# A change to a kernel

A Trainium2 kernel in raw Bass for eight cores. Each change is traced through the code before it is run; then its result is given, and at the end why.

## The inputs

From the reference program:

~~~python
D_MODEL = 1024
BATCH = 8
SEQ = 2048
DEPTH = 1
DEC_BATCH = 128
DEC_SEQ = 8
D_MIX = D_MODEL
D_A = D_MIX // 2
D_B = D_MIX - D_A
H_A = 4
DK_A = D_A // H_A
DV_A = D_A // H_A
H_B = 4
DH_B = D_B // H_B
CMLP_CHUNK = 128
GLA_CHUNK = 64
D_FF = -(-8 * D_MODEL // (3 * 256)) * 256
N_IN = 4 * D_A + 2 * D_B
EPS = 1e-6
def setup_inputs(seed: int = 0) -> dict:
    key = jax.random.key(seed)
    ks = jax.random.split(key, 24)
    def nrm(k, shape, s):
        return s * jax.random.normal(k, shape, jnp.float32)
    return {
        "x_prompt": nrm(ks[0], (BATCH, SEQ, D_MODEL), 1.0),
        "x_sample": nrm(ks[1], (DEC_BATCH, DEC_SEQ, D_MODEL), 1.0),
        "state_hgrn": nrm(ks[2], (DEPTH, DEC_BATCH, H_A, DK_A, DV_A), 0.5),
        "c_prompt": nrm(ks[3], (BATCH, D_MODEL), 1.0),
        "c_sample": nrm(ks[4], (DEC_BATCH, D_MODEL), 1.0),
        "lb_logits": nrm(ks[5], (DEPTH + 1, D_A), 0.1),
        "w_ada": nrm(ks[6], (DEPTH, D_MODEL, 6 * D_MODEL), 0.3 * D_MODEL ** -0.5),
        "b_ada": nrm(ks[7], (DEPTH, 6 * D_MODEL), 0.1),
        "norm_pre_mix": 1.0 + nrm(ks[8], (DEPTH, D_MODEL), 0.1),
        "norm_post_mix": 1.0 + nrm(ks[9], (DEPTH, D_MODEL), 0.1),
        "w_in": nrm(ks[10], (DEPTH, D_MODEL, N_IN), D_MODEL ** -0.5),
        "gnorm_w": 1.0 + nrm(ks[11], (DEPTH, DV_A), 0.1),
        "ln_v_g": 1.0 + nrm(ks[12], (DEPTH, D_B), 0.1),
        "ln_v_b": nrm(ks[13], (DEPTH, D_B), 0.1),
        "w_spatial": nrm(ks[14], (DEPTH, H_B, CMLP_CHUNK, CMLP_CHUNK), CMLP_CHUNK ** -0.5),
        "b_spatial": 1.0 + nrm(ks[15], (DEPTH, H_B, CMLP_CHUNK), 0.1),
        "w_out": nrm(ks[16], (DEPTH, D_MIX, D_MODEL), D_MIX ** -0.5),
        "norm_pre_ffn": 1.0 + nrm(ks[17], (DEPTH, D_MODEL), 0.1),
        "norm_post_ffn": 1.0 + nrm(ks[18], (DEPTH, D_MODEL), 0.1),
        "w_gate": nrm(ks[19], (DEPTH, D_MODEL, D_FF), D_MODEL ** -0.5),
        "w_up": nrm(ks[20], (DEPTH, D_MODEL, D_FF), D_MODEL ** -0.5),
        "w_down": nrm(ks[21], (DEPTH, D_FF, D_MODEL), D_FF ** -0.5),
    }
~~~

## The kernel

This version passes the check below. Parts that the changes do not touch are left out, as marked.

~~~python
import numpy as np
from contextlib import ExitStack
import concourse.bass as bass
import concourse.mybir as mybir
from concourse.bass_utils import run_bass_kernel_spmd
F32 = mybir.dt.float32
BF16 = mybir.dt.bfloat16
AF = mybir.ActivationFunctionType
ALU = mybir.AluOpType
D = 1024
NCORES = 8
SEQ = 2048
# ... lines 13 to 21 left out
F_, Q_, I_, V_, G_, U_ = 0, 1, 2, 3, 4, 5
WCOL = [512, 0, 1024, 2560, 1536, 2048]
# ... lines 24 to 47 left out
class Events:
    def __init__(self, nc, es, name, keys, step=1):
# ... lines 50 to 52 left out
        self.value = {k: step * (i + 1) for i, k in enumerate(self.keys)}
        self.step = step
        self.n = 0
    def at(self, key):
        assert self.keys[self.n] == key, (self.name, self.keys[self.n], key)
        self.n += 1
        return self.sem, self.step
    def by(self, key):
        return self.sem, self.value[key]
    def all(self):
        return self.sem, self.step * len(self.keys)
# ... lines 64 to 72 left out
def pe_order():
# ... lines 74 to 123 left out
    for n, u in enumerate(REST):
        out += [("gu", u)] + AFTER_UNIT.get(n, [])
    for n, i in enumerate(DOWN[0]):
# ... lines 127 to 138 left out
def build_nc():
    nc = bass.Bass("TRN2", target_bir_lowering=False, dynamic_dma_scratch_size=8192)
    din = lambda n, s: nc.dram_tensor(n, s, F32, kind="ExternalInput").ap()
    dout = lambda n, s: nc.dram_tensor(n, s, F32, kind="ExternalOutput").ap()
# ... lines 143 to 152 left out
    win_v = w_in.rearrange("(kc p) n -> p kc n", p=128)
# ... lines 154 to 157 left out
    xbuf = {("x", i): n % 2 for n, i in enumerate(TO)}
    xbuf.update({("y", i): (n + 1) % 2 for n, i in enumerate(YO)})
    xseq = [("x", i) for i in TO] + [("y", i) for i in YO]
    with ExitStack() as es:
        T = lambda name, shape, dt: es.enter_context(nc.sbuf_tensor(name, shape, dt))
        Ev = lambda name, keys, step=1: Events(nc, es, name, keys, step)
        wI = T("wI", [128, 6, 8, 512], BF16)
# ... lines 165 to 178 left out
        oab = T("oab", [128, D], BF16); oabT = T("oabT", [128, 8, 128], BF16)
        xr = T("xr", [128, 2, D], F32)
        mt = T("mt", [128, D], F32)
        Sst = T("Sst", [128, 512], F32); Sbf = T("Sbf", [128, 512], BF16)
        junk = T("junk", [128, D], BF16)
        Gbc = T("Gbc", [128, 2, D], F32)
        lng = T("lng", [128, 512], F32); lnb = T("lnb", [128, 512], F32)
        Bias = T("Bias", [128, 2, 512], F32)
        wsT = T("wsT", [128, 2, 512], BF16)
        Gs = T("Gs", [128, 6, 8, 17], F32)
        ident = T("ident", [128, 128], F32); identb = T("identb", [128, 128], BF16)
        Mc = T("Mc", [128, 128], F32); Ms = T("Ms", [128, 128], F32)
        colv = T("colv", [128, 128], F32)
        selP = T("selP", [17, 128], F32); selS = T("selS", [17, 128], F32); Rep8 = T("Rep8", [8, 128], F32)
        Esel = T("Esel", [128, 17], F32)
        scT = T("scT", [128, 8, 17], BF16)
        onesb = T("onesb", [128, 1], BF16); nhalf = T("nhalf", [128, 4], F32)
        ABt = T("ABt", [128, 8], F32); AB = T("AB", [128, 12], F32); gnh = T("gnh", [128, 1], F32)
        rowsum = T("rowsum", [128, 4], F32)
        PK = T("PK", [128, 2, 4, 4, 4], F32)
        PLS = T("PLS", [128, 64], F32)
        sso = T("sso", [128, 4], F32); ro = T("ro", [128, 4], F32)
        ssm = T("ssm", [128, 1], F32); rm = T("rm", [128, 1], F32)
        bns = T("bns", [128, 6], F32); bna = T("bna", [128, 2], F32); rl = T("rl", [128, 1], F32)
        ssp = T("ssp", [128, 2, 4], F32); rp = T("rp", [128, 2, 4], F32)
        ssS = T("ssS", [128, 1], F32); rS = T("rS", [128, 1], F32)
        pp = [es.enter_context(nc.psum_tensor("pp%d" % k, [128, 1024], F32)) for k in range(4)]
        ppb = [t.bitcast(BF16) for t in pp]
        bank = lambda b: pp[b // 2][:, (b % 2) * 512:(b % 2 + 1) * 512]
        bankb = lambda b: ppb[b // 2][:, (b % 2) * 1024:(b % 2 + 1) * 1024]
        flat = lambda t: t[:].rearrange("p a b -> p (a b)")
        xr_f = flat(xr)
        csb = xr[0:17, 0, :]; cth = xr[0:17, 1, :]
        s0slot = [xr_f[:, k * 512:(k + 1) * 512] for k in range(4)]
        s0bf = [oab[:, k * 512:(k + 1) * 512] for k in range(2)]
        oabT_f = flat(oabT)
        ktm = [oabT_f[:, k * 512:(k + 1) * 512] for k in range(2)]
        oiT = mxb
        wsraw = mt[:, 0:512]; wtmp = mt[:, 512:1024]
        wr = oab[0:8, :].bitcast(F32)
        vecs_sb = tg[:, 0:128]; ones = gv[:, 0:128]
        hT1_f = hT[:, 1].rearrange("p k n -> p (k n)")
        xS_b = xS[:].bitcast(BF16)
        Gbc1_b = Gbc[:, 1, :].bitcast(BF16)
        ada_at = {2: wO[:, 0:4096], 3: wO[:, 4096:8192], 0: qk[1][:, 0:4096], 1: hT1_f}
        adq_at = [qk[1][:, 0:2048], qk[1][:, 2048:4096]] + [(xS_b, Gbc1_b)[n % 2] for n in range(14)]
        vS = xS_b.rearrange("p (a n) -> p a n", a=4)
        grow = [mt, mt, mt, xS]
        vx_f = vx[:].rearrange("p a b c -> p (a b c)")
        wd_at = [qk[1][:, j * D:(j + 1) * D] for j in range(5)] + [vx_f[:, j * D:(j + 1) * D] for j in range(9)] + [wO[:, j * D:(j + 1) * D] for j in range(8)]
        ring = [qk[0][:, k * D:(k + 1) * D] for k in range(5)] + [t[:].bitcast(BF16) for t in (vst, tb, fb)]
        tf = [Pb, Pi]
        wI_f = wI[:].rearrange("p a k n -> p (a k n)")
        actS = [t[:].bitcast(BF16) for t in (kb, gv, tg)]
        def act_at(j, part, c0, n):
            if part == 2:
                return actS[j // 8][:, (j % 8) * 128:(j % 8 + 1) * 128]
            return wI_f[:, j * 1024 + part * 512 + c0:j * 1024 + part * 512 + c0 + n]
        vtok = lambda i: vx[:, 0, i % 5, :] if i else vS[:, 0, :]
        sg = lambda i: vx[:, 1, i % 5, :] if i else vS[:, 1, :]
        uu = lambda i: vx[:, 2, i % 5, :] if i else vS[:, 2, :]
        vln = lambda i: vx[:, 3, i % 5, :] if i else vS[:, 3, :]
        buf_of = lambda g: (g - 1) % 2
        kb_of = lambda g, h: mxb if g == 1 and h % 2 == 1 else kb
        def kd_of(g, h, c0, n):
            return qkS[:, 512 + h * 128 + c0:512 + h * 128 + c0 + n] if g == 0 else qk[buf_of(g)][:, 3072 + h * 512 + c0:3072 + h * 512 + c0 + n]
        def qd_at(i, h):
            return (h * 4 + pos_of(i)) * 192
        def h_of(i, kc):
            return hS[:, kc, :] if i == 0 else hT[:, buf_of(group_of(i)), kc, pos_of(i) * 128:(pos_of(i) + 1) * 128]
        e_con = Ev("pool_const", ["ones", "ident", "Mc", "identb", "selP0", "selP", "selS", "Rep8", "onesb", "nhalf", "PK1", "S0", "vst"])
        e_suP = Ev("pe_setup", ["Ms", "Esel", "vecsT", "cT", "wsT", "rws", "rep", "biasS"])
        e_suA = Ev("act_setup", ["colv", "ABt", "cth", "scT", "ws"])
        e_suD = Ev("dve_setup", ["Ms", "Esel", "ABs", "AB0", "AB4", "AB8", "gnh", "c1", "c2", "ws0", "wr", "rs", "bias", "ws1", "biasS"])
        e_ada = Ev("pe_ada", [1, 0]); e_adq = Ev("pe_adq", QUARTERS)
        e_md = Ev("dve_mod", [(1, 0), (1, 1), (0, 0)])
        e_mq = Ev("dve_modq", [q + (k,) for q in QUARTERS for k in ((0,) if q[0] == 3 else (0, 1))])
        def md_done(sec):
            return e_md.by((0, 0)) if sec == 0 else e_md.by((1, 1)) if sec == 1 else e_mq.by((sec, 3, 0 if sec == 3 else 1))
        e_gr = Ev("pe_grow", range(4)); e_grc = Ev("act_grow", range(4)); e_gb = Ev("pe_gbc", range(4)); e_gbc = Ev("act_gbc", range(4))
# ... lines 259 to 266 stand in the diff
        slot_of = {b: n % NRING for n, b in enumerate(BLOCKS)}
        l_xa = [Ev("ld_xa%d" % t, GROUP_NORMS, 16) for t in range(4)]
        l_xS = Ev("ld_xS", ["S1"], 16)
        l_xr = [Ev("ld_xr%d" % k, [key for key in xseq if xbuf[key] == k], 16) for k in range(2)]
        s_x1 = [Ev("st_x1_%d" % k, [i for i in TO if xbuf["x", i] == k], 16) for k in range(2)]
        s_y = [Ev("st_y%d" % k, [i for i in YO if xbuf["y", i] == k], 16) for k in range(2)]
        x1_stored = lambda i: s_x1[xbuf["x", i]].by(i)
        l_s0 = [Ev("ld_s0_%d" % k, range(4), 16) for k in range(4)]
        s_ss = [Ev("st_ss%d" % k, range(4), 16) for k in range(4)]
        s_sp = Ev("st_sp", [0], 16)
        s_v = Ev("st_v", [16, 0], 16)
        NRM = ["0", "1", "2", "3", "S1", "A", "B", "C", "S2", "D"]
        SQ = [(p, t) for p in NRM for t in (range(1) if p in ("S1", "S2") else range(4))]
        e_sq = Ev("act_sq", SQ); e_pp = Ev("pool_prstd", NRM); e_xs = Ev("dve_xs", SQ)
        e_tS = Ev("pe_tS", made("tS")); e_gm = Ev("dve_gm", made("tS")); e_hS = Ev("pool_hS", made("tS"))
        e_pe = Ev("pool_eps", range(len(NRM) + 4 * len(TO)))
        TRC = made("trc")
        e_trc = Ev("pe_trc", TRC); e_h = Ev("act_h", TRC)
        e_zf = Ev("pe_zf", FG); e_th = Ev("act_th", FG); e_f = Ev("pool_f", FG); e_k = Ev("pool_k", FG); e_vo = Ev("act_vst", FG)
        e_P = Ev("dve_P", FG); e_PK = Ev("dve_PK", FG); e_Pi = Ev("dve_Pi", FG); e_p2 = Ev("pool_p2", [k for k in FG if k[0]])
        e_zq = Ev("pe_zq", FG); e_qd = Ev("dve_qd", FG); e_kd = Ev("pool_kd", FG); e_vz = Ev("pool_vz", [0])
        e_pl = Ev("dve_PL", [k for k in FG if k[0]])
        e_zi = Ev("pe_zi", TO); e_zv = Ev("pe_zv", TO); e_zu = Ev("pe_zu", TO); e_zg = Ev("pe_zg", TO)
        e_vt = Ev("act_vtok", TO); e_uu = Ev("act_uu", TO); e_tg = Ev("act_tg", TO); e_sg = Ev("dve_sg", TO)
        e_gv = Ev("act_gv", TO); e_bn1 = Ev("dve_bn1", TO); e_bn = Ev("dve_bn", TO); e_rl = Ev("pool_rl", TO); e_xn = Ev("dve_xn", TO)
        e_vl = Ev("pool_vln", TO); e_vr1 = Ev("dve_vr1", [16, 0]); e_vr = Ev("dve_vrow", [16, 0])
        e_kx = Ev("pool_kx", PT); e_kf = Ev("pool_kf", TO)
        e_sc = Ev("pe_sc", TO); e_scm = Ev("dve_scm", TO); e_kt = Ev("pe_kt", TO); e_kc = Ev("act_ktok", TO)
        e_spt = Ev("pe_spt", TO); e_mx = Ev("dve_mx", TO); e_ob = Ev("pool_ob", TO)
        e_ds = Ev("pe_ds", PT); e_st = Ev("dve_st", PT); e_sb = Ev("act_Sbf", PT)
        e_o = Ev("pe_o", TO); e_osq = Ev("act_osq", [(i, h) for i in TO for h in range(4)]); e_po = Ev("pool_ro", TO); e_on = Ev("dve_on", TO)
        e_tr = Ev("pe_tr", TO); e_oT = Ev("act_oabT", TO)
        e_s0b = Ev("act_s0bf", range(NSAMP)); e_oi = Ev("pe_oi", range(NSAMP)); e_km = Ev("dve_ktm", range(NSAMP))
        e_sds = Ev("pe_sds", range(NSAMP)); e_sn1 = Ev("dve_sn1", range(NSAMP)); e_sn2 = Ev("dve_sn2", range(NSAMP)); e_oic = Ev("act_oi", [0])
        e_wo = Ev("pe_out", TO); e_dn = Ev("pe_down", YO)
        xseq_n = [("m", i) for i in TO] + [("d", i) for i in YO]
        e_msq = Ev("act_msq", xseq_n)
        e_rm = Ev("pool_rm", xseq_n)
        e_mt = Ev("dve_mt", xseq_n)
        e_x1 = Ev("pool_x1", TO); e_y = Ev("pool_y", YO)
        e_gu = Ev("pe_gu", UNITS); e_si = Ev("act_silu", UNITS); e_ac = Ev("dve_act", UNITS)
        norm_before = lambda kind, i: xseq_n[xseq_n.index((kind, i)) - 1]
        last_unit = {}
        for u in UNITS:
            last_unit[u[0], u[1]] = u
        fills = {}
        bank_drain = {0: e_suD.by("Esel"), 1: e_suA.by("colv"), 2: e_suA.by("scT")}
        drains = {"ada": lambda k: e_md.by((k, 0)), "tS": lambda n, k: e_gm.by((n, k)), "trc": lambda p, c: e_h.by((p, c)),
                  "f": lambda g, h: e_th.by((g, h)), "q": lambda g, h: e_qd.by((g, h)),
                  "wsT": lambda: e_suA.by("ws"), "rws": lambda: e_suD.by("rs"), "rep": lambda: e_suD.by("ws1"), "biasS": lambda: e_suD.by("biasS"),
                  "zi": lambda i: e_vt.by(i), "zv": lambda i: e_gv.by(i), "zu": lambda i: e_uu.by(i), "zg": lambda i: e_sg.by(i),
                  "sc": lambda i: e_scm.by(i), "kt": lambda i: e_kc.by(i), "spt": lambda i: e_mx.by(i), "tr": lambda i: e_oT.by(i),
                  "ds": lambda i: e_st.by(i), "o": lambda i: e_on.by(i), "wo": lambda i: e_mt.by(("m", i)), "dn": lambda i: e_mt.by(("d", i)),
                  "gr": lambda n: e_grc.by(n), "gb": lambda n: e_gbc.by(n),
                  "adq": lambda sec, k: e_mq.by((sec, k, 0))}
        count = [0, 0, 0]
        wide = False
        for key in PE_ORDER:
            nm = key[0]
            if nm == "seq":
                j = key[1]
                fills[key] = ([4], [bank_drain.get(4)])
                if j == 0:
                    fills["oi"] = ([5], [bank_drain.get(5)])
                bank_drain[4] = e_sn2.by(j)
                bank_drain[5] = e_oic.by(0)
                continue
            if nm == "gu":
                u = key[1]
                if u == (1, 0, 0):
                    wide = True
                    count[0] += -count[0] % 8
                ring_n = 8 if wide else 4
                bs = [count[0] % ring_n, (count[0] + 1) % ring_n]
                count[0] += 2
                fills[key] = (bs, [bank_drain.get(b) for b in bs])
                bank_drain[bs[0]] = e_ac.by(u)
                bank_drain[bs[1]] = e_ac.by(u)
                continue
            if nm in ("wo", "gr", "gb"):
# ... lines 347 to 366 left out
        def pe_program(e):
# ... lines 368 to 386 left out
            def ada(sec):
                b = take("ada", sec)
                e.wait_ge(*l_ada[sec].all())
# ... lines 390 to 404 left out
            def by_head(kind, g, h, out):
                if g == 0:
                    for hh in range(4):
                        i_ = project(out[:, hh * 128:(hh + 1) * 128], lambda kc: wI[:, kind, kc, hh * 128:(hh + 1) * 128], lambda kc: hS[:, kc, :])
                    return i_
                return project(out, lambda kc: wI[:, kind, kc, h * 128:(h + 1) * 128], lambda kc: hT[:, buf_of(g), kc, :])
            def by_token(kind, i, out):
                return project(out, lambda kc: h_of(i, kc), lambda kc: wI[:, kind, kc, :])
# ... lines 413 to 477 left out
                for h in range(4):
                    i_ = e.matmul(out[:, h * 128:(h + 1) * 128], lhsT=ktm[j % 2][:, h * 128:(h + 1) * 128], rhs=vtok(0)[:, h * 128:(h + 1) * 128], start=True, stop=True)
                i_.then_inc(*e_sds.at(j))
            def mixed_transposes(i):
                take("tr", i)
                e.wait_ge(*e_on.by(i))
                e.wait_ge(*e_ob.by(i))
                for c in range(8):
                    i_ = e.transpose(out=bankb(b_of("tr", i))[:, c * 128:(c + 1) * 128], in_=oab[:, c * 128:(c + 1) * 128], identity=identb[:])
                i_.then_inc(*e_tr.at(i))
            def project_out(i):
                take("wo", i)
                e.wait_ge(*e_oT.by(i))
                if i == 1:
                    e.wait_ge(*l_wo.by(0))
                for half in range(2):
                    i_ = project(pp[3][:, half * 512:(half + 1) * 512], lambda kc: oabT[:, kc, :], lambda kc: wO[:, kc * D + half * 512:kc * D + (half + 1) * 512])
                i_.then_inc(*e_wo.at(i))
            def gate_rows(n):
                take("gr", n)
                e.wait_ge(*md_done(2 if n < 2 else 5))
                for c in range(8):
                    i_ = e.transpose(out=pp[3][0:17, c * 128:(c + 1) * 128], in_=Gs[:, 4 + n // 2, c, :], identity=ident[:])
                i_.then_inc(*e_gr.at(n))
            def gate_rows_spread(n):
                take("gb", n)
                e.wait_ge(*e_grc.by(n))
                for half in range(2):
                    i_ = e.matmul(pp[3][:, half * 512:(half + 1) * 512], lhsT=(selP if n % 2 == 0 else selS)[:], rhs=grow[n][0:17, half * 512:(half + 1) * 512], start=True, stop=True)
                i_.then_inc(*e_gb.at(n))
            def gate_up(u):
                sg_, j, part = u
                take("gu", u)
                n = 128 if part == 2 else 512
                if j == 0:
                    e.wait_ge(*(e_hS.by(("S2", 1)) if part == 2 else e_h.by(((("A", "B"), ("C", "D"))[sg_][part], 7))))
                src = lambda kc: hS[:, kc, :] if part == 2 else hT[:, part, kc, :]
                for k, w in enumerate(("gate", "up")):
                    blk = slot_of[sg_, j, w]
                    e.wait_ge(*l_blk[blk].by((sg_, j, w)))
                    i_ = project(bank(fills["gu", u][0][k])[:, 0:n], lambda kc: ring[blk][:, kc * 128:(kc + 1) * 128], src)
                i_.then_inc(*e_gu.at(u))
            def down(i):
                take("dn", i)
                pr = pp[fills["dn", i][0][0] // 2]
                sg_ = 0 if 1 <= i <= 8 else 1
                part = 2 if i == 0 else ((i - 1) // 4) % 2
                c0 = 0 if i == 0 else pos_of(i) * 128
                for half in range(2):
                    for j in range(NJ):
                        if half == 0 and i in (1, 9):
                            e.wait_ge(*l_wd[j // 2].all())
                            e.wait_ge(*e_ac.by(last_unit[sg_, j]))
                        i_ = e.matmul(pr[:, half * 512:(half + 1) * 512], lhsT=act_at(j, part, c0, 128), rhs=wd_at[j][:, half * 512:(half + 1) * 512], start=(j == 0), stop=(j == NJ - 1))
                i_.then_inc(*e_dn.at(i))
            for key in PE_ORDER:
                nm = key[0]
                if nm == "ada":
                    ada(key[1])
                elif nm == "adq":
                    quarter(key[1], key[2])
                elif nm == "tS":
                    out = take(*key)
                    e.wait_ge(*e_xs.by((key[1], 0)))
                    for c in range(4):
                        cc = key[2] * 4 + c
                        i_ = e.transpose(out=out[:, c * 128:(c + 1) * 128], in_=(xS if key[1] == "S1" else mt)[:, cc * 128:(cc + 1) * 128], identity=ident[:])
                    i_.then_inc(*e_tS.at(key[1:]))
                elif nm == "trc":
                    out = take(*key)
                    p, c = key[1:]
                    for t in range(4):
                        if c == 0:
                            e.wait_ge(*e_xs.by((p, t)))
                        i_ = e.transpose(out=out[:, t * 128:(t + 1) * 128], in_=xa[:, t, c * 128:(c + 1) * 128], identity=ident[:])
                    i_.then_inc(*e_trc.at((p, c)))
                elif nm == "f":
                    g, h = key[1:]
                    out = take(*key)
                    if g == 0:
# ... lines 558 to 571 stand in the diff
                    out = take(*key)
                    kind, ev = {"zi": (I_, e_zi), "zv": (V_, e_zv), "zg": (G_, e_zg), "zu": (U_, e_zu)}[nm]
                    if i == 1:
                        e.wait_ge(*l_win[kind].by(0))
                    by_token(kind, i, out).then_inc(*ev.at(i))
                elif nm == "wsT":
                    out = take("wsT")
                    e.wait_ge(*l_ws.by(0))
                    for h in range(4):
                        i_ = e.transpose(out=out[:, h * 128:(h + 1) * 128], in_=wsraw[:, h * 128:(h + 1) * 128], identity=ident[:])
                    i_.then_inc(*e_suP.at("wsT"))
                elif nm == "rws":
                    out = take("rws")
                    e.wait_ge(*e_suD.by("ws0"))
                    for h in range(4):
                        i_ = e.matmul(out[:, h:h + 1], lhsT=wsT[:, 0, h * 128:(h + 1) * 128], rhs=onesb[:], start=True, stop=True)
                    i_.then_inc(*e_suP.at("rws"))
                elif nm == "rep":
                    out = take("rep")
                    e.wait_ge(*e_suD.by("wr"))
                    e.matmul(out, lhsT=Rep8[:], rhs=wr, start=True, stop=True).then_inc(*e_suP.at("rep"))
                elif nm == "biasS":
                    out = take("biasS")
                    e.wait_ge(*e_suD.by("bias"))
                    e.matmul(out, lhsT=Rep8[:], rhs=Bias[0:8, 0, :], start=True, stop=True).then_inc(*e_suP.at("biasS"))
                elif nm == "seq":
                    sequence(key[1])
                elif nm == "gu":
                    gate_up(key[1])
                elif nm == "gb":
                    gate_rows_spread(key[1])
                else:
                    {"sc": scores, "kt": key_transposes, "spt": spatial, "ds": state_step, "o": outputs, "tr": mixed_transposes,
                     "wo": project_out, "gr": gate_rows, "dn": down}[nm](key[1])
        def act_program(e):
            e.wait_ge(*e_suP.by("vecsT"))
            e.activation(out=colv[:], in_=bank(1)[:, 0:128], func=AF.Copy).then_inc(*e_suA.at("colv"))
            e.wait_ge(*e_suD.by("ABs"))
            e.activation(out=ABt[:, 4:8], in_=ABt[:, 0:4], func=AF.Tanh, scale=0.5).then_inc(*e_suA.at("ABt"))
            e.wait_ge(*l_c.by(0))
            e.activation(out=cth, in_=csb, func=AF.Tanh, scale=0.5).then_inc(*e_suA.at("cth"))
            e.wait_ge(*e_suP.by("cT"))
            e.activation(out=scT[:], in_=bank(2)[:, 0:136].rearrange("p (k s) -> p k s", s=17), func=AF.Copy).then_inc(*e_suA.at("scT"))
            junk_before = [None]
            def oi_copy():
                e.wait_ge(*e_oi.by(NSAMP - 1))
                e.wait_ge(*e_ob.by(0))
                e.activation(out=oiT[:], in_=bank(5), func=AF.Copy).then_inc(*e_oic.at(0))
            def square(out_ev, src, n, scale, acc):
                if junk_before[0] is not None:
                    e.wait_ge(*junk_before[0])
                junk_before[0] = out_ev[0].by(out_ev[1])
                e.activation(out=junk[:, 0:n], in_=src, func=AF.Square, scale=scale, accum_out=acc).then_inc(*out_ev[0].at(out_ev[1]))
            def norm_squares(p, ts=range(4)):
                if p in ("S1", "S2"):
                    if p == "S1":
                        e.wait_ge(*l_xS.by(p))
                    else:
                        e.wait_ge(*e_x1.by(0))
                    square((e_sq, (p, 0)), xS[:] if p == "S1" else xr[:, xbuf["x", 0], :], D, 1 / 32, ssS[:])
                    return
                k = GROUP_NORMS.index(p)
                if k >= 2:
                    e.wait_ge(*e_pp.by(GROUP_NORMS[k - 2]))
                for t in ts:
                    e.wait_ge(*l_xa[t].by(p))
                    square((e_sq, (p, t)), xa[:, t, :], D, 1 / 32, ssp[:, k % 2, t:t + 1])
            def modulate(p, c):
                e.wait_ge(*e_trc.by((p, c)))
                b = HBUF[p]
                if c == 0:
                    if p == "0":
                        e.wait_ge(*md_done(0))
                    elif p == "1":
                        e.wait_ge(*e_ada.by(0))
                    elif p in ("2", "3"):
                        e.wait_ge(*e_zg.by(4 * (int(p) - 1)))
                    elif p == "A":
                        e.wait_ge(*md_done(3))
                        e.wait_ge(*md_done(4))
# ... lines 652 to 723 left out
            def out_square(kind, i):
                e.wait_ge(*(e_wo if kind == "m" else e_dn).by(i))
                if (kind, i) != ("m", 1):
                    e.wait_ge(*e_rm.by(norm_before(kind, i)))
                pr = pp[3] if kind == "m" else pp[fills["dn", i][0][0] // 2]
                square((e_msq, (kind, i)), pr[:, :], D, 1 / 32, ssm[:])
# ... lines 730 to 843 left out
            for n, u in enumerate(REST):
# ... lines 845 to 867 left out
            for n, i in enumerate(DOWN[0]):
# ... lines 869 to 884 left out
        def dve_program(e):
# ... lines 886 to 1045 left out
            def post_norm(kind, i):
                e.wait_ge(*e_rm.by((kind, i)))
                smp = 1 if i == 0 else 0
                if kind == "m":
# ... lines 1050 to 1065 left out
                pr = pp[3] if kind == "m" else pp[fills["dn", i][0][0] // 2]
                e.scalar_tensor_tensor(out=mt[:], in0=pr[:, :], scalar=rm[:, 0:1], in1=Gbc[:, smp, :], op0=ALU.mult, op1=ALU.mult).then_inc(*e_mt.at((kind, i)))
# ... lines 1068 to 1177 left out
            for n, u in enumerate(REST):
# ... lines 1179 to 1198 left out
            for n, i in enumerate(DOWN[0]):
# ... lines 1200 to 1207 left out
        def pool_program(e):
# ... lines 1209 to 1277 left out
                if n > 0:
                    e.wait_ge(*e_qd.by(FG[n - 1]))
                e.tensor_tensor(out=p2b[:].rearrange("p (t i) -> p t i", t=4), in0=bc(Pb[:, 64:65], [[128, 4], [1, 64]]), in1=bc(Pb[:, 63:64], [[128, 4], [0, 64]]), op=ALU.mult).then_inc(*e_p2.at((g, h)))
            def decay_k(g, h):
                e.wait_ge(*e_Pi.by((g, h)))
                e.wait_ge(*e_k.by((g, h)))
                if h == 0 and g >= 3:
                    e.wait_ge(*e_sc.by(4 * (g - 2)))
                    e.wait_ge(*e_kf.by(4 * (g - 2)))
                elif g == 2 and h == 0:
                    e.wait_ge(*e_adq.by((2, 1)))
                out = qkS[:, 512:1024] if g == 0 else kd_of(g, h, 0, 512)
                e.tensor_tensor(out=out, in0=kb_of(g, h)[:], in1=Pi[:], op=ALU.mult).then_inc(*e_kd.at((g, h)))
            def keys(i):
                g = group_of(i)
                if i == 0:
                    e.wait_ge(*e_kd.by((0, 0)))
                    e.wait_ge(*e_PK.by((0, 0)))
                    e.wait_ge(*e_kt.by(16))
                    e.tensor_tensor(out=kf[:].rearrange("p (a i) -> p a i", i=8), in0=qkS[:, 512:1024].rearrange("p (a i) -> p a i", i=8), in1=bc(PLS[:, 0:1], [[1, 64], [0, 8]]), op=ALU.mult).then_inc(*e_kf.at(i))
                    return
                b, t = buf_of(g), pos_of(i)
                e.wait_ge(*e_kd.by((g, 3)))
                e.wait_ge(*e_PK.by((g, 3)))
                src = bc(kd_of(g, 0, t * 128, 1), [[512, 4], [64, 2], [1, 64]])
                if i > 1:
                    e.wait_ge(*e_sc.by(i - 1))
                    e.wait_ge(*e_kt.by(i - 1))
                e.tensor_tensor(out=kx[:].rearrange("p (h c i) -> p h c i", h=4, c=2), in0=src, in1=bc(PK[:, b, t, 0, 0:1], [[1, 4], [4, 2], [0, 64]]), op=ALU.mult).then_inc(*e_kx.at(i))
                e.tensor_tensor(out=kf[:].rearrange("p (h c i) -> p h c i", h=4, c=2), in0=src, in1=bc(PK[:, b, t, 2, 0:1], [[1, 4], [4, 2], [0, 64]]), op=ALU.mult).then_inc(*e_kf.at(i))
            def gated_mix(i):
                e.wait_ge(*e_mx.by(i))
                e.wait_ge(*e_uu.by(i))
                if i == 1:
                    e.wait_ge(*e_suP.by("rep"))
                else:
                    e.wait_ge(*e_tr.by(before(i)))
                if i == 0:
                    e.wait_ge(*e_oi.by(NSAMP - 1))
                e.tensor_tensor(out=oab[:, 512:1024], in0=mxb[:], in1=uu(i), op=ALU.mult).then_inc(*e_ob.at(i))
            def value_rstd(i):
                e.wait_ge(*e_bn.by(i))
                if i != 1:
                    e.wait_ge(*e_xn.by(before(i)))
                rstd(rl[:], bna[:, 1:2], 1, e_rl.at(i))
            def value_gain(i):
                e.wait_ge(*e_xn.by(i))
                if i >= 6:
                    e.wait_ge(*e_spt.by(i - 5))
                if i == 1:
                    e.wait_ge(*l_ln.all())
                e.tensor_tensor(out=vln(i), in0=gv[:], in1=lng[:], op=ALU.mult).then_inc(*e_vl.at(i))
            def out_rstd(kind, i):
                e.wait_ge(*e_msq.by((kind, i)))
                if (kind, i) != ("m", 1):
                    e.wait_ge(*e_mt.by(norm_before(kind, i)))
                rstd(rm[:], ssm[:], 1, e_rm.at((kind, i)))
            def residual(kind, i):
                e.wait_ge(*e_mt.by((kind, i)))
                key = ("x" if kind == "m" else "y", i)
                b = xbuf[key]
                e.wait_ge(*l_xr[b].by(key))
                e.tensor_tensor(out=xr[:, b, :], in0=mt[:], in1=xr[:, b, :], op=ALU.add).then_inc(*(e_x1 if kind == "m" else e_y).at(i))
            def output_rstd(i):
                e.wait_ge(*e_osq.by((i, 3)))
                if i != 1:
                    e.wait_ge(*e_on.by(before(i)))
                rstd(ro[:], sso[:], 4, e_po.at(i))
            blk_next = [0]
            def blocks_upto(n):
                while blk_next[0] < min(n, len(BLOCKS)):
                    k = blk_next[0]
                    sg_, j, w = BLOCKS[k]
                    if k == 0:
                        e.wait_ge(*e_o.by(12))
                    elif k == 5:
                        e.wait_ge(*e_P.by((4, 3)))
                        e.wait_ge(*e_k.by((4, 3)))
                    elif k >= NRING:
                        e.wait_ge(*e_gu.by(last_unit[BLOCKS[k - NRING][0:2]]))
# ... lines 1358 to 1372 stand in the diff
            for h in range(4):
                second_half(1, h)
                if h < 3:
                    forget(1, h + 1)
                decay_k(1, h)
            value_rstd(1)
            value_gain(1)
            for n in range(2):
                load_quarter(n)
            value_rstd(2)
            value_gain(2)
            norm_rstd("1")
            e.dma_start(out=wO[:].rearrange("p (k n) -> p k n", k=8), in_=wout_v).then_inc(*l_wo.at(0))
            for i in (3, 4):
                value_rstd(i)
                value_gain(i)
            for n in range(2, 4):
                load_quarter(n)
            keys(1)
            for R in ROUNDS:
                s, r, v, m, x = of_round(R)
                if v is not None:
                    forget(s, r)
                if R > 21:
                    blocks_upto({22: 14, 23: 18, 24: 22}[R])
                if m is not None:
                    gated_mix(m)
                if v is not None:
                    second_half(s, r)
                if m is not None:
                    output_rstd(m)
                if x is not None:
                    out_rstd("m", x)
                if R == 16:
                    norm_rstd("S1")
                if R == 20:
                    norm_rstd("B")
                    value_rstd(0)
                    value_gain(0)
                if v is not None:
                    decay_k(s, r)
                if R < 23:
                    keys(R - 6)
                if R == 19:
                    blocks_upto(NRING)
                if x is not None:
                    residual("m", x)
                if v is not None:
                    value_rstd(v)
                if R == 18:
                    forget(0, 0)
                    e.wait_ge(*e_P.by((0, 0)))
                    e.memset(vst[:], 0.0).then_inc(*e_vz.at(0))
                    decay_k(0, 0)
                if v is not None:
                    value_gain(v)
                if 8 <= R <= 13:
                    for n in range(4 + 2 * (R - 8), 6 + 2 * (R - 8)):
                        e.wait_ge(*e_adq.by(QUARTERS[n - 2]))
                        load_quarter(n)
                if R == 17:
                    sample_shift("S1")
                if r == 0 and s < 5:
                    norm_rstd(NORM_OF_SLOT[s])
            e.wait_ge(*e_wo.by(16))
            for j in range(5):
                e.dma_start(out=wd_at[j], in_=w_down[j * 128:(j + 1) * 128, :]).then_inc(*l_wd[j // 2].at(j))
            wd_next = 5
            for n, u in enumerate(REST):
                if u[2] == 1:
                    blocks_upto(2 * u[1] + NRING)
                if n == 0:
                    keys(0)
                if n == 14:
                    gated_mix(0)
                if n == 16:
                    output_rstd(0)
                if n == 18:
                    norm_rstd("C")
                    out_rstd("m", 0)
# ... lines 1453 to 1464 left out
            for n, i in enumerate(DOWN[0]):
# ... lines 1466 to 1474 left out
        def sp_program(e):
# ... lines 1476 to 1486 left out
            def load_x(kind, i):
                b = xbuf[kind, i]
                e.dma_start(out=xr[:, b, :], in_=x_of(i) if kind == "x" else x1d[i]).then_inc(*l_xr[b].at((kind, i)))
# ... lines 1490 to 1498 left out
            for k, (dst, row) in enumerate(((lng, R_LNG), (lnb, R_LNB))):
# ... lines 1500 to 1539 left out
            for k in range(4):
                e.wait_ge(*s_ss[k].all())
# ... lines 1542 to 1544 left out
            for n, i in enumerate(YO):
# ... lines 1546 to 1557 left out
            for k in range(2):
                e.wait_ge(*s_y[k].all())
                e.wait_ge(*s_x1[k].all())
            for k in range(4):
                e.wait_ge(*s_ss[k].all())
            e.wait_ge(*s_sp.all())
            e.wait_ge(*s_v.all())
# ... lines 1565 to 1624 left out
~~~

## The check

Each version is built for the chip and then run in the instruction-level simulator with its race detector on. The run must end, and the outputs must be finite and agree with the reference within bounds. A version can fail by a data race, a semaphore race, a deadlock, NaN or inf, wrong values, a read of memory that it has not written, or a refusal by the build. The simulator fills memory that was never written with NaN and refuses most reads of bytes that still belong to an earlier tile. The race detector takes semaphore waits and drains, with what follows from them, as order. Queue order serves between TensorE's matmuls and transposes, except in the row-tile case below; on another engine it does not order a compute instruction's write after an earlier compute instruction's read, whatever the distance. It also counts as data races, when nothing orders them, two engines on one PSUM bank and 32-partition quadrant, reads included; two matmuls from different row tiles of one tiling mode into one bank and quadrant; and two Pool instructions in which different Q7 cores both read or both write the same 16 partitions, the cores being counted from each operand's start partition. A wait on an engine's compute instruction covers its earlier compute instructions. Most reads of SBUF or PSUM bytes last written under another tensor's name are refused, padding included.

## Change 1, to the kernel above

~~~diff
--- before.py
+++ after.py
@@ -259,8 +259,8 @@
         l_vecs = Ev("ld_vecs", [0], 16); l_c = Ev("ld_c", [0], 16); l_ws = Ev("ld_ws", [0], 16); l_ln = Ev("ld_ln", [0, 1], 16)
         l_ada = [Ev("ld_ada%d" % sec, range(2), 16) for sec in range(2)]
         l_adq = [Ev("ld_adq%d" % k, [q for n, q in enumerate(QUARTERS) if n % 4 == k], 16) for k in range(4)]
-        WP = [(F_, 0), (Q_, 0), (F_, 1), (Q_, 1), I_, V_, U_, G_]
-        l_win = {k: Ev("ld_win%d" % n, [0], 16) for n, k in enumerate(WP)}
+        WP = [("f", 0), ("f", 1), ("f", 2), ("f", 3), V_, I_, U_, G_]
+        l_win = {k: Ev("ld_win%d" % n, range(2 if n < 4 else 1), 16) for n, k in enumerate(WP)}
         l_wo = Ev("ld_wo", [0], 16)
         l_wd = [Ev("ld_wd%d" % k, (2 * k, 2 * k + 1), 16) for k in range(NJ // 2)]
         l_blk = [Ev("ld_blk%d" % k, [b for n, b in enumerate(BLOCKS) if n % NRING == k], 16) for k in range(NRING)]
@@ -558,14 +558,14 @@
                         e.wait_ge(*e_hS.by(("S1", 1)))
                     elif h == 0:
                         e.wait_ge(*e_h.by((GROUP_NORMS[g - 1], 7)))
-                    if g == 1 and h % 2 == 0:
-                        e.wait_ge(*l_win[F_, h // 2].by(0))
+                    if g == 1:
+                        e.wait_ge(*l_win["f", h].by(0))
                     by_head(F_, g, h, out).then_inc(*e_zf.at((g, h)))
                 elif nm == "q":
                     g, h = key[1:]
                     out = take(*key)
-                    if g == 1 and h % 2 == 0:
-                        e.wait_ge(*l_win[Q_, h // 2].by(0))
+                    if g == 1:
+                        e.wait_ge(*l_win["f", h].by(1))
                     by_head(Q_, g, h, out).then_inc(*e_zq.at((g, h)))
                 elif nm in ("zi", "zv", "zg", "zu"):
                     i = key[1]
@@ -1358,15 +1358,16 @@
                     e.dma_start(out=ring[k % NRING].rearrange("p (k n) -> p k n", k=8), in_=(wg_v if w == "gate" else wu_v)[:, :, j * 128:(j + 1) * 128]).then_inc(*l_blk[k % NRING].at((sg_, j, w)))
                     blk_next[0] += 1
             e.wait_ge(*e_con.by("vst"))
-            def load_pair(kind, p):
-                e.dma_start(out=wI[:, kind, :, p * 256:(p + 1) * 256], in_=win_v[:, :, WCOL[kind] + p * 256:WCOL[kind] + (p + 1) * 256]).then_inc(*l_win[kind, p].at(0))
+            def load_fq(h):
+                e.dma_start(out=wI[:, F_, :, h * 128:(h + 1) * 128], in_=win_v[:, :, WCOL[F_] + h * 128:WCOL[F_] + (h + 1) * 128]).then_inc(*l_win["f", h].at(0))
+                e.dma_start(out=wI[:, Q_, :, h * 128:(h + 1) * 128], in_=win_v[:, :, WCOL[Q_] + h * 128:WCOL[Q_] + (h + 1) * 128]).then_inc(*l_win["f", h].at(1))
             def load_cols(k):
                 e.dma_start(out=wI[:, k], in_=win_v[:, :, WCOL[k]:WCOL[k] + 512]).then_inc(*l_win[k].at(0))
-            load_pair(F_, 0)
-            load_pair(Q_, 0)
-            load_pair(F_, 1)
-            load_pair(Q_, 1)
+            load_fq(0)
+            load_fq(1)
             norm_rstd("0")
+            load_fq(2)
+            load_fq(3)
             for k in (I_, V_, U_, G_):
                 load_cols(k)
             forget(1, 0)
~~~

### Trace

1. The diff, hunk by hunk.
   - Hunk 1: `WP` replaces the four pair keys `(F_, 0) … (Q_, 1)` by `("f", 0)` to `("f", 3)` and swaps `V_` and `I_`. `l_win` gives the first four names two keys each (`range(2 if n < 4 else 1)`), step 16.
   - Hunk 2: the PE program, group 1. Branch "f" waits `l_win["f", h].by(0)` for every h, and branch "q" waits `l_win["f", h].by(1)`. Buffers: `wI[:, F_]` and `wI[:, Q_]`, columns h*128 to h*128+128.
   - Hunk 3: the Pool program. `load_fq(h)` issues two DMAs of [128, 8, 128] into `wI`, incrementing `l_win["f", h]` at keys 0 and 1. `norm_rstd("0")` moves between `load_fq(1)` and `load_fq(2)`.

2. Event values in hunk 1. `self.value = {k: step * (i + 1) ...}` with step 16 and keys 0, 1 gives `by(0)` = 16 and `by(1)` = 32. For `V_, I_, U_, G_` at n = 4..7 the range is `range(1)`, so `l_win[kind].by(0)` is 16 and `load_cols` uses `.at(0)` once each. Swapping `V_` and `I_` alters only the name `ld_win%d`; the dictionary still maps each kind to its own semaphore. There are eight semaphores before and eight after. The `at` assertion demands keys in order: `load_fq` calls `.at(0)`, then `.at(1)`, so it holds for h = 0, 1, 2, 3.

3. Geometry in hunk 3. For h = 0 the F load covers `wI` columns 0..127 from `w_in` columns 512..639 (`WCOL[0]` = 512); the Q load covers `wI` columns 0..127 of kind 1 from `w_in` columns 0..127 (`WCOL[1]` = 0). For h = 3 the F load covers 384..511 from 896..1023. `by_head` in group 1 reads `wI[:, kind, kc, h * 128:(h + 1) * 128]`, exactly the slice that `load_fq(h)` fills. All 512 columns of both kinds are covered, in four disjoint pieces, with destination and source of equal shape.

4. Legality. The source is `F32` and `wI` is `BF16`, so these loads cast. The Trainium skill, on DMA bandwidth and descriptors, ties casting to DMAs issued from GpSimd, and these are issued in `pool_program`. The last dim stays contiguous at 128 elements, and 128 partitions is the outermost dim. Nothing here changes the size of an allocation, so no space sum is due.

5. Is anything stuck by moving `norm_rstd("0")` ahead of `load_fq(2)`? Its body is not printed. It is the Pool side of `e_pp`, fed by `e_sq`, and the squares of group "0" wait on `l_xa[t].by(p)`, which are not weight loads. No printed wait on that path names `l_win["f", 2]` or `l_win["f", 3]`. The PE wait for h = 2 would merely be met later. Nothing printed shows a cycle.

6. Removed waits in hunk 2. Before, h = 0 and h = 2 waited on `l_win[F_, 0]` and `l_win[F_, 1]`, each with a single DMA on its own semaphore. Now every h has a wait, so no head is left without one; the question is what each wait proves. A use of the old pair keys in unprinted lines cannot be checked here.

7. Question: what does `e.wait_ge(*l_win["f", h].by(0))` prove? For h = 0, Pool executes
   `e.dma_start(out=wI[:, F_, ...]).then_inc(*l_win["f", h].at(0))`
   and, on the next line,
   `e.dma_start(out=wI[:, Q_, ...]).then_inc(*l_win["f", h].at(1))`.
   No Pool wait stands between them, so both DMAs are in flight together, and both add to one semaphore. The semaphore climbs from 0 to 32 in single engine increments, up to 16 from F and 16 from Q.

8. By hand: suppose 12 of the 16 engines have finished their F share and 4 have also finished their Q share. The semaphore then reads 12 + 4 = 16. The PE wait at 16 passes, and `by_head(F_, 1, 0, out)` reads `wI[:, F_, kc, 0:128]` on all 128 partitions, although four engines have not landed their F bytes. The value 16 therefore does not identify the F load.

9. Does queue order on Pool save it? Both DMAs are issued by one engine on one path. The DMA page of the Trainium skill says nothing orders DMAs across the 16 engines, and that a wait for DMA k's total can pass early when two DMAs in flight share a semaphore, because increments of the later one fill the count. It asks for one semaphore per in-flight slot. Issue order therefore does not close the question.

10. Does some other wait order the F load before that read? In branch "f" the other printed wait for g = 1, h = 0 is `e_h.by((GROUP_NORMS[0], 7))`, an ACT event on `hT`. It chains back to `e_pp`, the Pool rstd, after `load_fq(1)` is issued. An issued DMA is not a finished one, and no engine on that chain is shown waiting on `l_win`. The take of a PSUM bank concerns drains only. The wait stays open.

11. Contrast with other events where several loads share one semaphore. `l_wd` pairs `(2 * k, 2 * k + 1)` are awaited with `l_wd[j // 2].all()`, `l_ln` with `l_ln.all()` and `l_ada[sec]` with `l_ada[sec].all()`. Each of those waits asks for the full total, which every increment must contribute to. The new wait at 16 of 32 is a partial count.

12. The wait in branch "q": `by(1)` = 32 is the full total of both loads, so when it passes F and Q have both landed. That side is sound for h = 0..3. For h = 1, 2, 3 the F wait repeats the fault on its own semaphore: two unspaced DMAs and a wait at 16.

13. Remaining places. `forget(1, 0)` on Pool still follows the loads. The token branch keeps `l_win[kind].by(0)` with one DMA per semaphore, which is exact. `wI` is first read in group 1 by these branches; group 0 comes later through `hS`.

14. Weighing. The one fault found is the wait at 16 on a semaphore that two unordered DMAs increment, in all four heads. It does not depend on timing to exist: the increments of the F and Q loads are concurrent with a wait that either can help meet. The unordered read of `wI[:, F_]` is its consequence and could be reported as a data race, but the wait itself is met first. The forecast is a semaphore race at the first group-1 "f" wait.

Verdict before the run: it fails with a semaphore race (chance of passing: 6 in 100).

### Result

The version failed with a semaphore race.

~~~text
SemaphoreRace: PE (I-236) waits for semaphore $122 ld_win0 >= 16, which can be met by Pool (I-9225) (incremented it to 16) and also by Pool (I-9226) (incremented it to 32): on hardware the wait may pass after either.
~~~

## Trying a fix

Steps 7 to 9 found this fault: semaphore $122 `ld_win0` is `l_win["f", 0]`, PE I-236 waits for 16, and Pool I-9225 and I-9226 are its F and Q loads. The wait must demand all 32; the full count adds no semaphore and serves all heads.

~~~diff
--- before.py
+++ after.py
@@ -560,5 +560,5 @@
                         e.wait_ge(*e_h.by((GROUP_NORMS[g - 1], 7)))
                     if g == 1:
-                        e.wait_ge(*l_win["f", h].by(0))
+                        e.wait_ge(*l_win["f", h].all())
                     by_head(F_, g, h, out).then_inc(*e_zf.at((g, h)))
                 elif nm == "q":
~~~

At 32 both loads of a head must have contributed every increment, so the F wait has one meaning, and the later Q wait at 32 is already met. Neither load depends on that head's PE work, so no cycle is added, and the semaphore and space totals stay. Loads per head and `norm_rstd("0")` keep their new order. The remaining risk is a fault that the first stop hid in left-out lines or in the larger number of queued loads. Chance of passing: 91 in 100.

The patched version passed the check.

The run confirms the full-count wait in this check; it was not run on a chip. The patch cures the fault and gives up the overlap of a head's F projection with its Q load. The cause's "must demand all 32" is too strong: a semaphore for each load would serve too. "already met" guesses that "f" precedes "q" in the left-out order, and "Neither load depends on that head's PE work" rests for heads 2 and 3 on the unprinted `norm_rstd`. The patch still adds no cycle there, since `load_fq` issues the Q load after the F load with no wait between them.

## Why change 1 failed

The deciding rule is that a wait for part of a count identifies no load when two unordered DMAs add to it; only the full total does. It comes from the message and from the DMA page of the Trainium skill. Before the change each pair load had its own semaphore and one DMA, so 16 was the full total.

A chip is exposed too (not run). The same page reports, measured on trn2, that such a wait can pass before the earlier DMA has landed, leaving stale partitions. Here the matmul could read F weights not yet loaded.

The trace in hindsight. The forecast was right, and by the real cause. Steps 7 to 9 decided it, and step 8's 12 + 4 = 16 is a sound instance. Recounted: keys 0 and 1 give 16 and 32; the F load of `load_fq(3)` fills columns 384..511 from source columns 896..1023; both agree. Step 5 rested on the unprinted body of `norm_rstd`. Step 10 looked at the printed waits only. Step 11 does not say which of its loads are unspaced: the printed lines show it for `l_wd` alone; the loads of `l_ln` and `l_ada` are not printed. The first result settles that no wait there orders the two increments for head 0; it does not name the other three heads, which share the pattern. The patched version passed with all four waits changed together, and its pass bears out step 12's finding that 32 is a sound count.

To carry over. When a change puts two DMAs on one semaphore and orders the second's increments neither after the first's nor after the wait for them, check that every wait asks for the full total, or give each DMA its own semaphore; a wait for the first DMA's 16 does not identify that DMA.
